# A change to a kernel

A Trainium2 kernel in raw Bass. Each change is traced through the code before it is run; then its result is given, and at the end why.

## The inputs

From the reference program:

~~~python
D_MODEL = 1024
BATCH = 1
SEQ = 256
DEPTH = 2
D_MIX = D_MODEL
HEAD_DIM = 64
A_HEADS = 6
A_DIM = A_HEADS * HEAD_DIM
IDX_HEADS = 4
IDX_DIM = 64
TOPK_MAX = 256
Q_BLOCK = 128
B_HEADS = 6
B_DK = 64
B_DV = 64
B_DIM = B_HEADS * B_DV
HGRN_CHUNK = 64
C_GROUPS = 4
C_DIM = D_MIX - A_DIM - B_DIM
C_GROUP_DIM = C_DIM // C_GROUPS
C_CHUNK = 128
ROPE_THETA = 10000.0
F_DENSE = 2816
N_EXPERTS = 8
TOP_K = 2
F_EXPERT = 3584
N_DENSE = (DEPTH + 1) // 2
N_MOE = DEPTH // 2
EPS = 1e-6
IN_WIDTHS = (A_DIM, HEAD_DIM, HEAD_DIM, IDX_HEADS * IDX_DIM, IDX_DIM, IDX_HEADS, B_HEADS * B_DK, B_HEADS * B_DK, B_HEADS * B_DV, B_HEADS * B_DV, 2 * C_DIM)
IN_DIM = sum(IN_WIDTHS)
N_MEM = 256
SC_WIDTH = D_MODEL // 2
SC_GROUPS = 8
CONV_K = 3
POOL_WIDTH = D_MODEL // 2
POOL_WINDOWS = (2, 4, 8, 16)
POOL_GROUP = POOL_WIDTH // len(POOL_WINDOWS)
EVEN_IN = 3 * SC_WIDTH + POOL_WIDTH
EVEN_MIX = SC_WIDTH + POOL_WIDTH
ML_HEADS = 4
ML_HEAD_DIM = 128
ML_WIDTH = ML_HEADS * ML_HEAD_DIM
def setup_inputs(seed=0):
    out = dict(first_inputs(seed))
    for name, value in second_inputs(seed + 1).items():
        if name != "x":
            out[name + "_2"] = value
    return out
def setup_inputs(seed=0):
    import zlib
    import numpy as np
    out = dict(_drawn_inputs(seed))
    spreads = {}
    factors = {'hgrn_out_norm': 4.284,
     'gmlp_vnorm_g': 5.027,
     'gmlp_vnorm_b': 3.792,
     'gmlp_b_s': 6.053,
     'norm_xattn_g_2': 8.0,
     'mem_norm_g_2': 5.849,
     'od_q_norm_g_2': 8.0,
     'od_kv_norm_g_2': 8.0,
     'od_ml_norm_g_2': 3.313}
    for name, (base, spread) in spreads.items():
        noise = np.random.default_rng([zlib.crc32(name.encode()), seed]).standard_normal(out[name].shape)
        drawn = base * np.exp(spread * noise) if base else spread * noise
        out[name] = __import__('jax').numpy.asarray(drawn.astype(out[name].dtype))
    for name, factor in factors.items():
        out[name] = (out[name] * factor).astype(out[name].dtype)
    return out
~~~

## The kernel

This version passes the check below. Parts that the changes do not touch are left out, as marked.

~~~python
from contextlib import ExitStack
import numpy as np
import concourse.bass as bass
from concourse import mybir
F32 = mybir.dt.float32
R32 = mybir.dt.float32r
I32 = mybir.dt.int32
U8 = mybir.dt.uint8
ALU = mybir.AluOpType
ACT = mybir.ActivationFunctionType
AX = mybir.AxisListType.X
P = 128
S = 256
NT = S // P
D = 1024
KD = D // P
HD = 64
A_HEADS, IDX_HEADS, TOPK = 6, 4, 64
B_HEADS, PAIRS = 6, 3
CHUNK = 64
# ... lines 21 to 23 left out
F_DENSE, F_EXPERT, N_EXP = 2816, 3584, 8
FT = 256
# ... lines 26 to 32 left out
RING = 6
SLOT = 2048
LOAD = 32
# ... lines 36 to 68 left out
def signal(eng, ins, sem, value):
    ins.then_inc(sem, 1)
    eng.wait_ge(sem, value)
# ... lines 72 to 74 left out
    at, before = 0, {}
    for name, times in events.items():
        before[name] = at
# ... lines 78 to 80 left out
def r32(ap):
    return bass.AP(tensor=ROUNDED[ap.tensor.name], offset=ap.offset, ap=ap.ap)
def high(ap):
    return r32(ap).bitcast(F32)
def product(pe, out, a, b, start, stop):
    pe.matmul(out, r32(a[0]), r32(b[1]), start=start, stop=False, skip_group_check=True)
    pe.matmul(out, r32(a[1]), r32(b[0]), start=False, stop=False, skip_group_check=True)
    return pe.matmul(out, r32(a[0]), r32(b[0]), start=False, stop=stop, skip_group_check=True)
def rows_view(ap):
    return ap.rearrange("(k p) n -> p k n", p=P)
def job(core, loads, release):
    j = len(core.jobs)
    core.jobs.append((loads, release))
    return j
def chunks(ap, k, w):
    return ap[:, 0:k * w].rearrange('p (k w) -> p k w', k=k)
def gemm_jobs(core, view, col, w, k, release, early=None):
# ... lines 98 to 109 left out
        last = k0 + kk == k
# ... lines 111 to 114 left out
    for off, k, w, src in loads:
# ... lines 116 to 119 left out
def proj(core, name, src, waits, tiles, hi, ready=None, beside=None):
# ... lines 121 to 174 left out
    bank = c.pb[4 + 2 * (tl['t'] % 2) + half]
# ... lines 176 to 179 left out
def proj_split_act(c, act, st, j, kk, w, s):
    wait_job(c, act, j)
    H = len(st['hi'])
# ... lines 183 to 211 left out
    before = None
# ... lines 213 to 220 left out
        before = tl
# ... lines 222 to 230 left out
        for half in range(2):
# ... lines 232 to 240 left out
    before = None
# ... lines 242 to 251 left out
        before = tl
# ... lines 253 to 257 left out
    last = st['tiles'][-1]['t'] + 1
# ... lines 259 to 294 left out
        dve.tensor_scalar(c.xn[:, n, :], st['src'][:, n, :], c.rstd[:, n:n + 1], None, ALU.mult)\
# ... lines 296 to 307 left out
        both = c.hL[:, 2 * j:2 * j + 2, :]
# ... lines 309 to 312 left out
                o = dve.tensor_scalar(c.hL[:, kc, :], src, st['scale'](kc), st['shift'](kc), ALU.mult, ALU.add)
# ... lines 314 to 317 left out
                o = dve.scalar_tensor_tensor(r32(c.hL[:, kc, :]), src, st['scale'](kc), high(c.hT[:, kc, :]),
                                             ALU.mult, ALU.subtract)
# ... lines 320 to 360 left out
def ffn_stage(core, gate_view, up_view, up_col, down_view, gated, k):
    st = dict(kind='ffn', k=k, gate=gate_view, up=up_view, up_col=up_col, down=down_view, gated=gated,
              j0=len(core.jobs), steps=F_DENSE // FT, split0=core.n_steps)
# ... lines 364 to 382 left out
def ffn_sp(c, sp, st):
    k, j0, steps = st['k'], st['j0'], st['steps']
# ... lines 385 to 426 left out
        for h, src in enumerate(ada_source(c, st['ada'], part, k)):
# ... lines 428 to 463 left out
def ffn_hi(c, act, st, q, r, m):
    def landed(q, r, m):
# ... lines 466 to 471 left out
def ffn_pe(c, pe, st):
# ... lines 473 to 476 left out
    def gate_up(n, r, q, m):
        if n == 0:
            pe.wait_ge(c.s['gu_lo'], split_value(st, q, m))
        wh, wl = parts(q, r, 4)
        tok = slice(n * P, n * P + P)
        for i in range(4):
            x = 4 * q + i
            if n == 0 and isinstance(m, int) and m == 0:
                sem, v = st['ready'](x)
                pe.wait_ge(c.s[sem], v)
            mm = product(pe, c.pb[4 + n][:, :], (c.hT[:, x, tok], c.hL[:, x, tok]), (wh[:, i, :], wl[:, i, :]),
                         x == 0, x == KD - 1)
        return mm
    def turn(n, m):
        pe.wait_ge(c.s[f'ffn_act{n}'], m + (steps * k + 1))
        for a in range(2):
            mm = pe.transpose(c.pb[6 + n][:, a * P:a * P + P], c.fa[:, n, a * P:a * P + P], c.ident[:, :])
        mm.then_inc(c.s[f'ffn_turned{n}'], 1)
    def down(n, r, m, first, last):
        pe.wait_ge(c.s['down_lo'], split_value(st, 2, m))
        pe.wait_ge(c.s[f'ffn_actT{n}'], m + (steps * k + 1))
        wh, wl = parts(2, r, 2)
        for h in range(2):
            col = slice(h * 512, h * 512 + 512)
            for a in range(2):
                mm = product(pe, c.pb[2 * n + h][:, :], (c.faT[:, n, a, :], c.faL[:, n, a, :]),
                             (wh[:, a, col], wl[:, a, col]), first and a == 0, last and a == 1)
        mm.then_inc(c.s['ffn_down'], 1)
    def body(i, r, m):
        first = i == 0
        if not first:
            pe.wait_ge(c.s['ffn_act0'], m + steps * k)
        gate_up(0, r, 0, m)
        if not first:
            turn(1, m - 1)
        gate_up(0, r, 1, m).then_inc(c.s['ffn_gu'], 1)
        if not first:
            down(1, 1 - r, m - 1, i == 1, False)
        gate_up(1, r, 0, None)
        if st['ada'] is not None and i in (4, 8):
            ada_fold_cols_pe(c, pe, st['ada'], i // 4 - 1, c.pb[6][:, 2 * P:2 * P + 16])
        turn(0, m)
        gate_up(1, r, 1, None).then_inc(c.s['ffn_gu'], 1)
        down(0, r, m, first, i == steps - 1)
# ... lines 521 to 523 left out
def ffn_act(c, act, st):
# ... lines 525 to 528 left out
    def silu(n, m):
# ... lines 530 to 535 left out
    def body(i, r, m):
        more = i != steps - 1
        if i != 0:
            copyT(1, m - 1)
        if more:
            hi(0, 1 - r, m + 1)
        silu(0, m)
        if more:
            hi(1, 1 - r, m + 1)
        hi(2, r, m)
        copyT(0, m)
        silu(1, m)
    ffn_loop(act, st, body)
    copyT(1, steps - 1)
def ffn_dve(c, dve, st):
# ... lines 551 to 557 left out
    def lowT(n, m):
        dve.wait_ge(c.s[f'ffn_T_hi{n}'], m + (steps * k + 1))
        dve.tensor_tensor(r32(c.faL[:, n, :, :]), c.pb[6 + n][:, 0:2 * P].rearrange('p (a t) -> p a t', a=2),
                          high(c.faT[:, n, :, :]), ALU.subtract).then_inc(c.s[f'ffn_actT{n}'], 1)
    def body(i, r, m):
        more = i != steps - 1
        if i != 0:
            lowT(1, m - 1)
        if more:
            lo(0, 1 - r, m + 1)
        mult(0, m)
        if more:
            lo(1, 1 - r, m + 1)
        lo(2, r, m)
        lowT(0, m)
        ffn_ada_dve(c, dve, st, i, False)
        mult(1, m)
        ffn_ada_dve(c, dve, st, i, True)
        if st['ada'] is not None and i in (4, 8):
            ada_cols_dve(c, dve, st['ada'], i // 4 - 1, c.pb[6][:, 2 * P:2 * P + 16])
# ... lines 578 to 591 left out
ADA_PARTS = ((0, 1), (3, 4), (2, 5))
ADA_COLS = 2 * D
# ... lines 594 to 603 left out
    return dict(kind='ada', k=layer, part=part, own=[ada_job(core, layer, part, k) for k in range(KD)])
def ada_add(c, dve, layer, part, k, w):
    n = ada_number(layer, part, k)
    if k == 0:
        if n:
            dve.wait_ge(c.s['ada_folded'], n // KD)
        ins = dve.tensor_scalar(c.ada[:, :], w, c.condT[:, k:k + 1], None, ALU.mult)
    else:
        dve.wait_ge(c.s['ada_sum'], n)
        ins = dve.scalar_tensor_tensor(c.ada[:, :], w, c.condT[:, k:k + 1], c.ada[:, :], ALU.mult, ALU.add)
    ins.then_inc(c.s['ada_sum'], 1)
# ... lines 615 to 617 left out
def ada_fold_cols_pe(c, pe, layer, part, out):
    pe.wait_ge(c.s['ada_sum'], ada_number(layer, part, KD))
    for u in range(ADA_COLS // P):
        mm = pe.matmul(out[:, u:u + 1], c.ada[:, u * P:u * P + P], c.ones[:, 0:1], start=True, stop=True)
    mm.then_inc(c.s['ada_folded'], 1)
def ada_fold_rows_pe(c, pe, layer, banks):
    pe.wait_ge(c.s['ada_sum'], ada_number(layer, 2, KD))
    for i, bank in enumerate(banks):
        mm = pe.matmul(bank, c.ones[:, 0:P], c.ada[:, i * 512:i * 512 + 512], start=True, stop=True)
    mm.then_inc(c.s['ada_folded'], 1)
def ada_cols_dve(c, dve, layer, part, src):
    dve.wait_ge(c.s['ada_folded'], 3 * layer + part + 1)
    lo = 16 * part
    bias = COL2['b_ada'] + 48 * layer + 8 * ADA_PARTS[part][0]
# ... lines 632 to 636 left out
def ada_rows_dve(c, dve, layer, banks):
    dve.wait_ge(c.s['gate_bias'], 32 * (layer + 1))
    dve.wait_ge(c.s['ada_folded'], 3 * layer + 3)
    for i, bank in enumerate(banks):
        row = c.grow[:, i // 2, (i % 2) * 512:(i % 2) * 512 + 512]
        dve.tensor_tensor(row, row, bank, ALU.add).then_inc(c.s['ada_rows'], 1)
# ... lines 643 to 656 left out
def setup_act(c, act):
# ... lines 658 to 665 left out
    act.activation(c.condT[:, :], c.pb[5][:, 0:KD], ACT.Silu).then_inc(c.s['cond_ready'], 1)
# ... lines 667 to 719 left out
def setup_angles(c, dve):
# ... lines 721 to 728 left out
    turn = 2 * np.pi
# ... lines 730 to 764 left out
def setup_pe(c, pe):
    pe.wait_ge(c.s['consts_ready'], 1)
    pe.wait_ge(c.s['cond_loaded'], 16)
    pe.transpose(c.pb[5][:, 0:KD], c.crow, c.ident[0:KD, 0:KD]).then_inc(c.s['setup_turned'], 1)
# ... lines 769 to 790 left out
def attend_pe(c, pe, a):
    H = a['heads']
# ... lines 793 to 796 left out
        for bank, rows in enumerate(a['banks']):
# ... lines 798 to 820 left out
def attend_dve(c, dve, a):
    H = a['heads']
# ... lines 823 to 829 left out
        for bank, rows in enumerate(a['banks']):
# ... lines 831 to 838 left out
        dve.tensor_scalar(c.nmx[:, 0:H], c.mx[:, 0:H], -a['scale'], None, ALU.mult)\
# ... lines 840 to 858 left out
def attend_act(c, act, a):
    H = a['heads']
# ... lines 861 to 910 left out
def dsa_dve(c, dve, st):
# ... lines 912 to 935 left out
    for n in range(NT):
# ... lines 937 to 940 left out
        for h in range(IDX_HEADS):
# ... lines 942 to 944 left out
            else:
                ins = dve.scalar_tensor_tensor(score, r, c.iw[:, n, h:h + 1], score, ALU.mult, ALU.add)
                if h < IDX_HEADS - 1:
                    c.vstep(ins)
        ins.then_inc(c.s['dsa_score'], 1)
    for n in range(NT):
# ... lines 951 to 953 left out
        src = score
# ... lines 955 to 961 left out
        c.vstep(dve.tensor_scalar(sel, score, thr, None, ALU.is_gt, ALU.add, accum_out=c.cnt[:, 0:1]))
# ... lines 963 to 967 left out
        dve.tensor_scalar(sel, sel, 1.0, -NEG, ALU.subtract, ALU.mult).then_inc(c.s['dsa_sel'], 1)
# ... lines 969 to 1002 left out
def dsa_act(c, act, st):
# ... lines 1004 to 1010 left out
    for n in range(NT):
# ... lines 1012 to 1014 left out
        for g in range(2):
            ins = act.activation(rel[:, 2 * g:2 * g + 2, 0:s],
                                 c.pb[2 * n + g][:, :].rearrange('p (u s) -> p u s', s=S)[:, :, 0:s],
                                 ACT.Relu, scale=HD ** -0.5)
        ins.then_inc(c.s['dsa_rel'], 1)
# ... lines 1020 to 1031 left out
    b.D = [zT[:, 2 * w:3 * w], zT[:, 3 * w:4 * w]]
# ... lines 1033 to 1040 left out
def hgrn_dve(c, dve, st):
# ... lines 1042 to 1045 left out
    def to_act(ins, sem='hg_gate'):
        ins.then_inc(c.s[sem], 1)
# ... lines 1048 to 1076 left out
    def diff(lv):
        Dn = h.D[lv % 2]
        B = HG_LEVELS[lv]
        if B == 'cross':
            d4 = Dn.rearrange('p (a c t) -> p a c t', a=PAIRS, c=4)
            half = [P, PAIRS, 2, CHUNK]
            last = b4[:, :, :, CHUNK - 1:CHUNK]
# ... lines 1084 to 1087 left out
            ins = dve.tensor_tensor(d4[:, :, 3, :], b4[:, :, 3, :], last[:, :, 2, :].broadcast_to(one), ALU.add)
        elif B == CHUNK:
# ... lines 1090 to 1092 left out
            ins = dve.tensor_copy(dv[:, :, B:2 * B], bv[:, :, B:2 * B])
        else:
            dv, bv = by_block(Dn, B), by_block(h.b, B)
            nb = S * PAIRS // (2 * B)
            ins = dve.tensor_tensor(dv, bv, bv[:, :, B - 1:B].broadcast_to([P, nb, 2 * B]), ALU.subtract)
        ins.then_inc(c.s['hg_diff'], 1)
    def queries_keys(lv):
        B = P if HG_LEVELS[lv] == 'cross' else HG_LEVELS[lv]
# ... lines 1101 to 1108 left out
    def take(lv):
        for g, (glv, n) in enumerate(groups):
# ... lines 1111 to 1113 left out
            for par in range(2):
                src = c.pb[2 * (g % 4) + par][:, 0:3 * P].rearrange('p (m t) -> p m t', t=P)
                if lv == 0:
                    dst = h.cross[:, par * 3 * P:(par + 1) * 3 * P].rearrange('p (m t) -> p m t', t=P)
                    ins = dve.tensor_copy(dst, src)
                else:
                    mask = c.lmask[:, lv - 1, :].unsqueeze(1).broadcast_to([P, 3, P])
                    ins = dve.copy_predicated(c.AT[:, n, 3 * par:3 * par + 3, :], mask, src)
# ... lines 1122 to 1145 left out
def hgrn_act(c, act, st):
    k = st['k']
    h = hg_buffers(c)
    def log_one_plus(buf, n_in, n_out):
        act.wait_ge(c.s['hg_gate'], n_in)
        signal(act, act.activation(buf, buf, ACT.Exp, scale=-1.0), c.s['hg_log_e'], c.n_log_e + 1)
        c.n_log_e += 1
        act.activation(buf, buf, ACT.Ln, bias=1.0).then_inc(c.s['hg_log'], 1)
    g0, l0 = (0, 0) if k == 0 else (2, 2)
    log_one_plus(h.D[0], g0 + 1, l0 + 1)
    if k:
        log_one_plus(c.lbe[:, :], g0 + 2, l0 + 2)
        act.wait_ge(c.s['hg_gate'], g0 + 3)
        for p in range(PAIRS):
            v = slice(p * S, p * S + S)
            ins = act.activation(h.k[:, v], h.k[:, v], ACT.Exp, bias=c.lbl[:, p:p + 1])
        ins.then_inc(c.s['hg_log'], 1)
# ... lines 1163 to 1166 left out
    for lv in range(HG_EXPS):
        B = P if HG_LEVELS[lv] == 'cross' else HG_LEVELS[lv]
# ... lines 1169 to 1181 left out
def hgrn_pe(c, pe, st):
    k = st['k']
    h = hg_buffers(c)
    for g, (lv, n) in enumerate(hg_groups()):
# ... lines 1186 to 1195 left out
        for par in range(2):
            half = slice(HD * par, HD * par + HD)
# ... lines 1198 to 1230 left out
def gmlp_dve(c, dve, st):
# ... lines 1232 to 1245 left out
    for n in range(NT):
        dve.wait_ge(c.s['gm_mixed'], 2 * k + n + 1)
        for g in range(4):
            bs = COL2['gmlp_b_s'] + 4 * k + g
            u = c.z[:, n, Z_UV + 64 * g:Z_UV + 64 * g + 64]
            ins = dve.scalar_tensor_tensor(c.mix[:, n, 768 + 64 * g:832 + 64 * g], c.pb[2 + n][:, 64 * g:64 * g + 64],
                                           c.col2[:, bs:bs + 1], u, ALU.add, ALU.mult)
        ins.then_inc(c.s['mix_ready'], 1)
# ... lines 1254 to 1269 left out
def turn_pe(c, pe, st):
    for sem, v in st['ready']:
        pe.wait_ge(c.s[sem], v)
    for b, chunks in enumerate(st['banks']):
# ... lines 1274 to 1276 left out
        mm.then_inc(c.s['turned'], 1)
def turn_act(c, act, st):
    for b, chunks in enumerate(st['banks']):
        m = len(chunks)
        act.wait_ge(c.s['turned'], st['b0'] + b + 1)
        act.activation(r32(c.hT[:, chunks[0]:chunks[0] + m, :]), c.pb[b][:, 0:m * S].rearrange('p (m t) -> p m t', t=S),
                       ACT.Copy).then_inc(c.s['turn_hi'], 1)
def turn_dve(c, dve, st):
    for b, chunks in enumerate(st['banks']):
# ... lines 1286 to 1288 left out
        dve.tensor_tensor(r32(c.hL[part]), c.pb[b][:, 0:m * S].rearrange('p (m t) -> p m t', t=S), high(c.hT[part]),
                          ALU.subtract).then_inc(c.s['turn_lo'], 1)
# ... lines 1291 to 1293 left out
def even_dve(c, dve, st):
# ... lines 1295 to 1317 left out
    for b in range(2):
# ... lines 1319 to 1325 left out
        dve.tensor_tensor(r32(lo), lo, high(hi), ALU.subtract).then_inc(c.s['ev_mixT'], 1)
# ... lines 1327 to 1329 left out
        mm = pe.matmul(c.pb[g // 2][:, (g % 2) * S:(g % 2) * S + S], c.wpool[:, g, :], c.L[:, g * S:g * S + S],
                       start=True, stop=True)
# ... lines 1332 to 1341 left out
    return dict(kind='xa', att=attend_plan(core, a))
# ... lines 1343 to 1353 left out
def mlstm_dve(c, dve, st):
# ... lines 1355 to 1357 left out
    H = ML_HEADS
# ... lines 1359 to 1372 left out
    dve.wait_ge(c.s['ml_tensor'], ML_TENSOR['turned'] + 1)
    signal(dve, dve.tensor_copy(c.gcols[:, :], c.pb[1][:, 0:4 * H]), c.s['ml_vector'], ML_VECTOR['cols'] + 1)
    w = c.PT[:, 0:3 * H * P].rearrange('p (x h t) -> p x h t', x=3, h=H)
    for x, (m, n) in enumerate(ML_TILES):
        for h in range(H):
            row = c.pb[2 + h // 2][:, (h % 2) * S + n * P:(h % 2) * S + n * P + P]
            a = c.gcols[:, m * H + h:m * H + h + 1]
            if m == n:
                ins = dve.scalar_tensor_tensor(w[:, x, h, :], row, a, c.maskK[:, :], ALU.add, ALU.min)
            else:
                ins = dve.tensor_scalar(w[:, x, h, :], row, a, 0.0, ALU.add, ALU.min)
        ins.then_inc(c.s['ml_vector'], 1)
# ... lines 1385 to 1391 left out
    sums = c.pb[1][:, 0:NT * H]
# ... lines 1393 to 1395 left out
    for n in range(NT):
        bank = c.pb[0 if n == 0 else 7]
# ... lines 1398 to 1416 left out
def mlstm_act(c, act, st):
# ... lines 1418 to 1420 left out
    act.activation(r[:, 2, :], r[:, 2, :], ACT.Ln, bias=1.0).then_inc(c.s['ml_scalar'], 1)
# ... lines 1422 to 1427 left out
    act.activation(em, em, ACT.Exp, scale=-1.0).then_inc(c.s['ml_scalar'], 1)
# ... lines 1429 to 1434 left out
def mlstm_pe(c, pe, st):
    H = ML_HEADS
# ... lines 1437 to 1453 left out
        mm = pe.matmul(c.pb[2 + h // 2][:, (h % 2) * S:(h % 2) * S + S], c.selT[0:H, h, :], c.grows[:, 5, :],
                       start=True, stop=True)
    mm.then_inc(c.s['ml_tensor'], 1)
    pe.wait_ge(c.s['ml_vector'], ML_VECTOR['cols'] + 1)
    for n in range(NT):
        pe.wait_ge(c.s['ml_vector'], ML_VECTOR['sw'] + (1 if n == 0 else 3))
        bank = c.pb[0 if n == 0 else 7]
# ... lines 1461 to 1485 left out
def mla_in_dve(c, dve, st):
# ... lines 1487 to 1497 left out
    dve.tensor_tensor(r32(c.hL[:, 0:5, :]), c.hL[:, 0:5, :], high(c.rT[:, 0:5, :]), ALU.subtract).then_inc(c.s['la_ready'], 1)
# ... lines 1499 to 1518 left out
    return dict(kind='mla', evacuated=ready, att=attend_plan(core, a))
# ... lines 1520 to 1534 left out
def mla_evacuate(c, eng, par):
    for b in range(par, 8, 2):
        n, what, h0 = b // 4, (b // 2) % 2, 4 * (b % 2)
        eng.wait_ge(c.s['la_T'], b + 1)
        src = c.pb[b][0:QKW, :].rearrange('p (h t) -> p h t', h=4)
        dst = c.zT[0:QKW, 8 * what + h0:8 * what + h0 + 4, n * P:n * P + P]
        ins = eng.tensor_copy(dst, src) if par else eng.activation(dst, src, ACT.Copy)
        ins.then_inc(c.s['la_T_' + 'ab'[par]], 1)
# ... lines 1543 to 1557 left out
MOE_STEPS = F_EXPERT // FT
MO_TENSOR = in_order(logits=1, counts=1, rows=1, spread=8, summed=1)
MO_VECTOR = in_order(logit_less=1, chosen=1, slots=1, rows_in=1, spread_in=8)
def moe_stage(core):
    st = dict(kind='moe', j0=len(core.jobs), split0=core.n_steps)
    core.n_steps += MOE_STEPS * N_EXP
    assert MOE_STEPS % 2 == 0
    for e in range(N_EXP):
# ... lines 1566 to 1577 stand in the diff
        w = w.rearrange('p (k s n) -> p k s n', k=4, s=2)
        for s, view in enumerate((c.moe_gate, c.moe_up)):
            sp.dma_start(w[:, :, s, :], view[:, bass.ds(e * KD + 4 * q, 4), bass.ds(i * FT, FT)]).then_inc(sem, 16)
    else:
        w = w.rearrange('p (k n) -> p k n', k=2)
        for a in range(2):
            sp.dma_start(w[:, a:a + 1, :], c.moe_down[:, bass.ds(m * 2 + a, 1), :])\
              .then_inc(sem, 16)
def moe_pass_sp(c, sp, st, p):
    j0 = st['j0']
# ... lines 1588 to 1598 stand in the diff
        load(2, None, None, 1 - r, m - 1)
    for m in range(3):
        for q in range(2):
            load(q, 0, m, m % 2, m, m < 2)
# ... lines 1603 to 1613 left out
    last = N_EXP * MOE_STEPS - 1
    load(2, None, None, last % 2, last)
def overflow(c, eng, run):
    eng.wait_ge(c.s['me_count'], 1)
    most = eng.value_load(c.count[0:1, 0:1], min_val=0, max_val=S)
    with eng.If(most > P):
        run()
# ... lines 1621 to 1676 stand in the diff
            for a in range(2):
# ... lines 1678 to 1710 stand in the diff
        pe.wait_ge(c.s[sem], v)
    for n in range(NT):
        for i, h in enumerate((c.hL, c.hT)):
            for kc in range(KD):
                mm = pe.matmul(c.pb[0][:, n * N_EXP:n * N_EXP + N_EXP], high(h[:, kc, n * P:n * P + P]),
                               c.wrouter[:, kc, :], start=i + kc == 0, stop=i == 1 and kc == KD - 1)
# ... lines 1717 to 1724 left out
        mm = pe.matmul(c.pb[1][:, 16:16 + N_EXP], c.ones[:, 0:P], c.chosen[:, n, :], start=n == 0, stop=n == NT - 1)
# ... lines 1726 to 1745 left out
                      skip_group_check=True)
    moe_pass_pe(c, pe, st, 0)
    overflow(c, pe, lambda: moe_pass_pe(c, pe, st, 1))
    pe.matmul(c.pb[0][:, 0:S], c.zero[:, 0:P], c.zero[:, :], start=False, stop=True, skip_group_check=True)\
# ... lines 1750 to 1795 stand in the diff
    moe_pass_act(c, act, st, 0)
    overflow(c, act, lambda: moe_pass_act(c, act, st, 1))
def moe_pass_dve(c, dve, st, p):
    E = moe_sems(c, p)
    def one_hot(e1):
        for n in range(NT):
# ... lines 1802 to 1845 stand in the diff
        lg = c.logits[:, n, :]
        c.vstep(dve.tensor_copy(lg, c.pb[0][:, n * N_EXP:n * N_EXP + N_EXP]))
        c.vstep(dve.max(c.top8[:, :], lg))
        sel, eq, pre = c.chosen[:, n, :], c.meq[:, 0:8], c.meq[:, 8:16]
# ... lines 1850 to 1873 left out
    dve.tensor_copy(c.mrows[:, :, :], c.pb[2][0:N_EXP, :].rearrange('p (a t) -> p a t', a=2)).then_inc(c.s['mo_vector'], 1)
# ... lines 1875 to 1892 left out
def make_plan(c):
# ... lines 1894 to 1906 left out
    def norm(src, scale, shift=None, waits=None, mod=0):
        k = number('norm')
        add(dict(kind='norm', k=k, src=src, scale=scale, shift=shift, waits=waits or x_waits(), mod=mod))
# ... lines 1910 to 1954 left out
    add(dict(kind='final', k=0, waits=x_waits(), gain=t['g_final']))
    updates[0] += 1
    add(dict(kind='mem'))
    for l in range(2):
# ... lines 1959 to 1986 left out
        gu = rows_view(t['ffn_w_gate_up_2'][l])
        ffn(gu, gu, F_DENSE, rows_view(t['ffn_w_down_2'][l]), False, h)
    add(dict(kind='final', k=1, waits=x_waits(), gain=t['final_norm_g_2']))
# ... lines 1990 to 1994 left out
    for st, after in zip(stages, stages[1:]):
# ... lines 1996 to 2002 left out
def build(nc, tensors, out, stop=None):
    c = Core()
    c.t = tensors
    with ExitStack() as ctx:
        def sb(name, shape, dt=F32):
            return ctx.enter_context(nc.sbuf_tensor(name, shape, dt))
        def shared(name, shape):
            with nc.sbuf_tensor(name + '_rounded', shape, R32) as rounded:
                ROUNDED[name] = rounded
            return sb(name, shape)
        class Semaphores(dict):
            def __missing__(self, name):
                self[name] = ctx.enter_context(nc.semaphore(name))
                return self[name]
# ... lines 2017 to 2023 stand in the diff
        c.hsplit = (c.hT, c.hL)
        c.zall = shared('z', [P, 3 * SLOT])
        c.z = c.zall[:, 0:NT * IN1].rearrange('p (n f) -> p n f', n=NT)
        c.zT = shared('zT', [P, 16, S])
        c.mix = shared('mix', [P, NT, D])
        c.ring = shared('ring', [P, RING, SLOT])
        c.rT = shared('rT', [P, 7, S])
        c.L = shared('L', [P, 2048])
        c.PT = shared('PT', [P, 2048])
        c.AT = shared('AT', [P, NT, B_HEADS, P])
        c.grow = sb('grow', [P, NT, D])
        c.gain = c.grow[:, 0, :]
# ... lines 2036 to 2042 stand in the diff
        c.mlg, c.gbias = sb('mlg', [P, 512]), sb('gbias', [P, 8])
        c.ident, c.triT = sb('ident', [P, P]), sb('triT', [P, P])
        c.ones, c.zero = sb('ones', [P, S]), sb('zero', [P, S])
        c.maskQ2, c.maskK = sb('maskQ2', [P, 2 * P]), sb('maskK', [P, P])
        c.resume, c.selT = sb('resume', [P, S]), sb('selT', [P, 8, P])
        c.neghalf, c.invf = sb('neghalf', [P, 16]), sb('invf', [P, 32])
# ... lines 2049 to 2065 left out
        zf = c.zall[:, :]
# ... lines 2067 to 2071 left out
        c.prow1, c.prow2, c.crow = zTf[:, 1024:1152], zTf[:, 1152:1280], zTf[0:KD, 1280:1408]
        c.wsraw = zTf[:, 1536:2560].rearrange('p (g s) -> p g s', g=8)
        c.grows = c.rT[0:ML_HEADS, :, :]
        c.mrows = c.rT[0:N_EXP, 0:2, :]
        c.fs = c.L[:, 0:512].rearrange('p (n f) -> p n f', n=NT)
        c.fa = c.L[:, 512:1024].rearrange('p (n f) -> p n f', n=NT)
# ... lines 2078 to 2088 stand in the diff
        zT0, zT1 = zTf[:, 0:SLOT], zTf[:, SLOT:2 * SLOT]
        PTf, Lf = c.PT[:, :], c.L[:, :]
        c.ada_slot = [c.xn[:, :, :].rearrange('p n d -> p (n d)'), zf[:, 2 * SLOT:3 * SLOT]]
        c.hi_in = [PTf, mixf, Lf]
        c.hi_latent = [PTf, zT0, zT1]
        c.hi_out = c.hi_ffn = [PTf, zT0, zT1, mixf, zf[:, 0:SLOT], zf[:, SLOT:2 * SLOT]]
# ... lines 2095 to 2100 left out
        c.turn = dict(b=0)
# ... lines 2102 to 2110 left out
        def _(sp):
            j = 0
            for st in stages:
# ... lines 2114 to 2119 left out
                else:
# ... lines 2121 to 2123 left out
                    for x in mine:
                        assert x == j
                        if j >= RING:
                            sem, v = c.jobs[j - RING][1]
# ... lines 2128 to 2169 left out
PE = dict(norm=norm_pe, proj=proj_pe, dsa=dsa_pe, gmlp=gmlp_pe, hgrn=hgrn_pe, turn=turn_pe, ffn=ffn_pe,
          moe=moe_pe, even=even_pe, xa=xa_pe, mlstm=mlstm_pe, mla_in=mla_in_pe, mla=mla_pe)
# ... lines 2172 to 2192 left out
~~~

## The check

Each version is built for the chip and then run in the instruction-level simulator with its race detector on. The run must end, and the outputs must be finite and agree with the reference within bounds. A version can fail by a data race, a semaphore race, a deadlock, NaN or inf, wrong values, a read of memory that it has not written, or a refusal by the build. The simulator fills memory that was never written with NaN and refuses most reads of bytes that still belong to an earlier tile.

## Change 1, to the kernel above

~~~diff
--- before.py
+++ after.py
@@ -1566,12 +1566,16 @@
         for i in range(MOE_STEPS):
             m = e * MOE_STEPS + i + 1
             for q in range(3):
-                job(core, None, ('me_gu0' if q < 2 else 'me_down0', m))
+                job(core, None, ('me_gu' if q < 2 else 'me_down', m))
     return st
+MOE_COUNTS = dict(onehot=N_EXP, gathered=4 * N_EXP, hTa=4 * N_EXP, hTb=4 * N_EXP, hLe_sum=4 * N_EXP, sums=N_EXP, ye=N_EXP,
+                  scat=N_EXP) | {name: MOE_STEPS * N_EXP for name in
+                                 ('gu', 'down', 'silu', 'act', 'T_hi', 'turned', 'actT')}
 def moe_sems(c, p):
-    E = {name: c.s[name if p == 0 else f'me_{name}1'] for name in ('gu_hi', 'gu_lo', 'down_hi', 'down_lo')}
-    return E | {name: c.s[f'me_{name}{p}'] for name in
-            ('gu', 'down', 'silu', 'act', 'T_hi', 'turned', 'actT', 'onehot', 'gathered', 'hTa', 'hTb', 'sums', 'ye', 'scat', 'hLe_sum')}
+    E = {name: c.s[name if p == 0 else f'again_{name}'] for name in ('gu_hi', 'gu_lo', 'down_hi', 'down_lo')}
+    return E | {name: c.s[f'me_{name}'] for name in MOE_COUNTS}
+def moe_before(p, name):
+    return p * MOE_COUNTS[name]
 def moe_load(c, sp, q, e, i, m, slot, sem):
     w = c.ring[:, slot, :]
     if q < 2:
@@ -1588,11 +1592,11 @@
     E = moe_sems(c, p)
     def load(q, e, i, r, m, first=False):
         if not first:
-            sp.wait_ge(E['gu'] if q < 2 else E['down'], m - 1)
+            sp.wait_ge(E['gu' if q < 2 else 'down'], m + (moe_before(p, 'gu') - 1))
         elif p == 0:
             sem, v = c.jobs[j0 + 3 * r + q - RING][1]
             sp.wait_ge(c.s[sem], v)
-        moe_load(c, sp, q, e, i, m, (j0 + 3 * r + q) % RING, c.again[r] if p else c.landed[(j0 + 3 * r + q) % RING])
+        moe_load(c, sp, q, e, i, m, (j0 + 3 * r + q) % RING, (c.again if p else c.landed)[(j0 + 3 * r + q) % RING])
     def step(e, i, r, m):
         load(0, e, i, r, m)
         load(1, e, i, r, m)
@@ -1621,56 +1625,76 @@
 def moe_sp(c, sp, st):
     moe_pass_sp(c, sp, st, 0)
     def again():
-        for q in (0, 2):
-            sp.wait_ge(c.s['me_gu0' if q == 0 else 'me_down0'], N_EXP * MOE_STEPS)
+        for name in ('gu', 'down'):
+            sp.wait_ge(c.s[f'me_{name}'], N_EXP * MOE_STEPS)
         moe_pass_sp(c, sp, st, 1)
-        sp.wait_ge(c.s['me_gu1'], N_EXP * MOE_STEPS)
-        sp.wait_ge(c.s['me_down1'], N_EXP * MOE_STEPS)
+        for name in ('gu', 'down'):
+            sp.wait_ge(c.s[f'me_{name}'], 2 * N_EXP * MOE_STEPS)
     overflow(c, sp, again)
 def moe_split_value(st, q, m, p):
     return split_value(st if p == 0 else dict(split0=0), q, m)
-def moe_loop(eng, body, end):
-    def expert(e, last):
-        m0 = e * MOE_STEPS
-        with eng.Fori(0, MOE_STEPS // 2 - 1) as it:
+GATHER_STEP = MOE_STEPS - 4
+def moe_experts(eng, expert):
+    with eng.Fori(0, (N_EXP - 2) // 2) as pair:
+        for half in range(2):
+            expert(pair * 2 + half, pair * (2 * MOE_STEPS) + half * MOE_STEPS, half, None)
+    for e in (N_EXP - 2, N_EXP - 1):
+        expert(e, e * MOE_STEPS, e % 2, e)
+def moe_body_loop(eng, body, extra, next_extra, end):
+    def expert(e, m0, half, known):
+        last = known == N_EXP - 1
+        with eng.Fori(1, GATHER_STEP // 2) as it:
             for r in range(2):
-                body(r, m0 + it * 2 + r, 2)
-        for r in range(2):
-            body(r, m0 + (MOE_STEPS - 2 + r), 1 - r if last else 2)
-        end(e, last)
-    with eng.Fori(0, N_EXP - 1) as e:
-        expert(e, False)
-    expert(N_EXP - 1, True)
+                body(r, m0 + it * 2 + r, 2, None)
+        for i in range(GATHER_STEP, MOE_STEPS):
+            ahead = min(2, MOE_STEPS - 1 - i) if last else 2
+            body(i % 2, m0 + i, ahead, None if last else (lambda i=i: extra(e, half, i - GATHER_STEP)))
+        if last:
+            end(e)
+            return
+        body(0, m0 + MOE_STEPS, 2, lambda: next_extra(e, known))
+        body(1, m0 + (MOE_STEPS + 1), 2, None)
+    for r in range(2):
+        body(r, r, 2, None)
+    moe_experts(eng, expert)
+def first_gather(c, g):
+    return c.pb[4 + g][:, 0:S]
+def later_gather(c):
+    return c.pb[7][:, S:2 * S]
 def moe_pass_pe(c, pe, st, p):
     E = moe_sems(c, p)
     G, T = c.pb[6], c.pb[7]
-    def gather(e1, half):
-        pe.wait_ge(E['onehot'], e1)
-        bank = (G, T)[half]
-        for kc in range(4):
+    def gather(e1, g, out, before):
+        if g == 0:
+            pe.wait_ge(E['onehot'], e1 + moe_before(p, 'onehot'))
+        elif before is not None:
+            pe.wait_ge(E['hTb'], before + moe_before(p, 'hTb'))
+        for i in range(2):
+            kc = 2 * g + i
             for n in range(NT):
-                mm = pe.matmul(bank[:, kc * P:kc * P + P], c.xn[:, n, (4 * half + kc) * P:(4 * half + kc) * P + P],
-                               c.onehot[:, n, :], start=n == 0, stop=n == NT - 1)
+                mm = pe.matmul(out[:, i * P:i * P + P], c.xn[:, n, kc * P:kc * P + P], c.onehot[:, n, :],
+                               start=n == 0, stop=n == NT - 1)
         mm.then_inc(E['gathered'], 1)
     def parts(q, r, n):
         slot = ffn_slot(st, q, r)
         return chunks(c.hi_moe[slot], n, SLOT // n), chunks(c.ring[:, slot, :], n, SLOT // n)
-    def gate_up(r, m):
+    def gate_up(half, r, m):
+        hTe, hLe = c.hTe[half], c.hLe[half]
         for q in range(2):
             pe.wait_ge(E['gu_lo'], moe_split_value(st, q, m, p))
             wh, wl = parts(q, r, 4)
             for i in range(4):
                 x = 4 * q + i
-                mm = product(pe, G[:, :], (c.hTe[:, x, :], c.hLe[:, x, :]), (wh[:, i, :], wl[:, i, :]), x == 0, x == KD - 1)
+                mm = product(pe, G[:, :], (hTe[:, x, :], hLe[:, x, :]), (wh[:, i, :], wl[:, i, :]), x == 0, x == KD - 1)
         mm.then_inc(E['gu'], 1)
     def turn(m):
-        pe.wait_ge(E['act'], m + 1)
+        pe.wait_ge(E['act'], m + 1 + moe_before(p, 'act'))
         for a in range(2):
             mm = pe.transpose(T[:, a * P:a * P + P], c.fa[:, 0, a * P:a * P + P], c.ident[:, :])
         mm.then_inc(E['turned'], 1)
     def down(r, m, first, last):
         pe.wait_ge(E['down_lo'], moe_split_value(st, 2, m, p))
-        pe.wait_ge(E['actT'], m + 1)
+        pe.wait_ge(E['actT'], m + 1 + moe_before(p, 'actT'))
         wh, wl = parts(2, r, 2)
         for h in range(2):
             col = slice(h * 512, h * 512 + 512)
@@ -1678,33 +1702,51 @@
                 mm = product(pe, c.pb[4 + h][:, :], (c.faT[:, 0, a, :], c.faL[:, 0, a, :]), (wh[:, a, col], wl[:, a, col]),
                              first and a == 0, last and a == 1)
         mm.then_inc(E['down'], 1)
-    gather(1, 0)
-    gather(1, 1)
-    with pe.Fori(0, N_EXP) as e:
-        m0 = e * MOE_STEPS
-        pe.wait_ge(E['hTb'], e * 2 + 2)
-        gate_up(0, m0)
-        turn(m0)
-        gate_up(1, m0 + 1)
-        down(0, m0, True, False)
-        turn(m0 + 1)
-        with pe.Fori(1, MOE_STEPS // 2) as it:
-            for r in range(2):
-                m = m0 + it * 2 + r
-                gate_up(r, m)
-                down(1 - r, m - 1, False, False)
-                turn(m)
-        last = m0 + (MOE_STEPS - 1)
-        gather(e + 2, 0)
-        down(1, last, False, True)
-        gather(e + 2, 1)
-        pe.wait_ge(E['ye'], e + 1)
-        pe.wait_ge(E['sums'], e + 1)
+    def scatter(e):
+        pe.wait_ge(E['ye'], e + 1 + moe_before(p, 'ye'))
+        pe.wait_ge(E['sums'], e + 1 + moe_before(p, 'sums'))
         for n in range(NT):
             for h in range(2):
                 mm = pe.matmul(c.pb[2 * n + h][:, :], c.combine[:, n * P:n * P + P], c.ye[:, h * 512:h * 512 + 512],
                                start=False, stop=False, skip_group_check=True)
         mm.then_inc(E['scat'], 1)
+    def expert(e, m0, half, known):
+        last = known == N_EXP - 1
+        with pe.Fori(1, GATHER_STEP // 2) as it:
+            for r in range(2):
+                m = m0 + it * 2 + r
+                gate_up(half, r, m)
+                down(1 - r, m - 1, False, False)
+                turn(m)
+        for i in range(GATHER_STEP, MOE_STEPS):
+            g = i - GATHER_STEP
+            gate_up(half, i % 2, m0 + i)
+            down(1 - i % 2, m0 + (i - 1), False, False)
+            if not last:
+                gather(e + 2, g, later_gather(c), e * 4 + (4 + g))
+            turn(m0 + i)
+        if last:
+            down(1, m0 + (MOE_STEPS - 1), False, True)
+            scatter(e)
+            return
+        m1 = m0 + MOE_STEPS
+        pe.wait_ge(E['hTb'], e * 4 + 8 + moe_before(p, 'hTb'))
+        gate_up(1 - half, 0, m1)
+        down(1, m0 + (MOE_STEPS - 1), False, True)
+        turn(m1)
+        gate_up(1 - half, 1, m0 + (MOE_STEPS + 1))
+        scatter(e)
+        down(0, m1, True, False)
+        turn(m0 + (MOE_STEPS + 1))
+    for g in range(4):
+        gather(1, g, first_gather(c, g), None)
+    pe.wait_ge(E['hTb'], 4 + moe_before(p, 'hTb'))
+    gate_up(0, 0, 0)
+    turn(0)
+    gate_up(0, 1, 1)
+    down(0, 0, True, False)
+    turn(1)
+    moe_experts(pe, expert)
 def moe_pe(c, pe, st):
     pe.wait_ge(c.s['late_loaded'], 16 * N_LATE)
     for sem, v in st['hT']:
@@ -1750,46 +1792,45 @@
       .then_inc(c.s['mo_tensor'], 1)
 def moe_pass_act(c, act, st, p):
     E = moe_sems(c, p)
-    def take_gather(e1):
-        for half in range(2):
-            act.wait_ge(E['gathered'], e1 * 2 - 1 + half)
-            for i in range(4):
-                kc = 4 * half + i
-                ins = act.activation(r32(c.hTe[:, kc, :]), c.pb[6 + half][:, i * P:i * P + P], ACT.Identity,
-                                     bias=c.modC[:, 16 + kc:17 + kc], scale=c.modA[:, 8 + kc:9 + kc])
-            ins.then_inc(E['hTa'], 1)
+    def take_gather(e, half, g, src):
+        act.wait_ge(E['gathered'], e * 4 + (g + 1) + moe_before(p, 'gathered'))
+        for i in range(2):
+            kc = 2 * g + i
+            ins = act.activation(r32(c.hTe[half][:, kc, :]), src[:, i * P:i * P + P], ACT.Identity,
+                                 bias=c.modC[:, 16 + kc:17 + kc], scale=c.modA[:, 8 + kc:9 + kc])
+        ins.then_inc(E['hTa'], 1)
     def landed(q, r, m):
         j = st['j0'] + 3 * r + q
         if p == 0:
             act.wait_ge(c.landed[j % RING], (m - r) * (LOAD // 2) + LOAD * (j // RING + 1))
-        elif q < 2:
-            act.wait_ge(c.again[r], (m - r) * (3 * LOAD // 2) + 2 * LOAD)
         else:
-            act.wait_ge(c.again[r], (m - r) * (3 * LOAD // 2) + 3 * LOAD)
+            act.wait_ge(c.again[j % RING], (m - r) * (LOAD // 2) + LOAD)
     def hi(q, r, m):
         split_hi(c, act, st, q, r, m, c.hi_moe, landed, E[split_names(q)[0]])
-    def body(r, m, ahead):
-        act.wait_ge(E['gu'], m + 1)
+    def body(r, m, ahead, extra):
+        act.wait_ge(E['gu'], m + 1 + moe_before(p, 'gu'))
         act.activation(c.fs[:, 0, :], c.pb[6][:, 0:FT], ACT.Silu).then_inc(E['silu'], 1)
         if ahead:
             hi(1, 1 - r, m + 1)
-        act.wait_ge(E['turned'], m + 1)
+        act.wait_ge(E['turned'], m + 1 + moe_before(p, 'turned'))
+        if extra:
+            extra()
         act.activation(r32(c.faT[:, 0, :, :]), c.pb[7][:, 0:2 * P].rearrange('p (a t) -> p a t', a=2), ACT.Copy)\
            .then_inc(E['T_hi'], 1)
         hi(2, r, m)
         if ahead == 2:
             hi(0, r, m + 2)
-    def end(e, last):
-        take_gather(e + 2)
-        act.wait_ge(E['down'], (e + 1) * MOE_STEPS)
+    def take_sum(e, known=None):
+        act.wait_ge(E['down'], (e + 1) * MOE_STEPS + moe_before(p, 'down'))
         for h in range(2):
             ins = act.activation(c.ye[:, h * 512:h * 512 + 512], c.pb[4 + h][:, :], ACT.Copy)
         ins.then_inc(E['ye'], 1)
     hi(0, 0, 0)
     hi(1, 0, 0)
     hi(0, 1, 1)
-    take_gather(1)
-    moe_loop(act, body, end)
+    for g in range(4):
+        take_gather(0, 0, g, first_gather(c, g))
+    moe_body_loop(act, body, lambda e, half, g: take_gather(e + 1, 1 - half, g, later_gather(c)), take_sum, take_sum)
 def moe_act(c, act, st):
     act.wait_ge(c.s['mo_vector'], MO_VECTOR['logit_less'] + 1)
     act.activation(c.mexp[:, :], c.mexp[:, :], ACT.Exp).then_inc(c.s['mo_exp'], 1)
@@ -1802,44 +1843,48 @@
             ins = dve.tensor_tensor(c.onehot[:, n, :], c.slotF2[:, p * P:p * P + P],
                                     c.slots[:, n, bass.ds(e1 - 1, 1)].broadcast_to([P, P]), ALU.is_equal)
         ins.then_inc(E['onehot'], 1)
-    def take_gather(e1):
-        for half in range(2):
-            dve.wait_ge(E['hTa'], e1 * 2 - 1 + half)
-            for i in range(4):
-                kc = 4 * half + i
-                ins = dve.tensor_scalar(c.hLe[:, kc, :], c.pb[6 + half][:, i * P:i * P + P],
-                                        c.modA[:, 8 + kc:9 + kc], c.modC[:, 16 + kc:17 + kc], ALU.mult, ALU.add)
-            signal(dve, ins, E['hLe_sum'], e1 * 2 - 1 + half)
-            v = slice(4 * half, 4 * half + 4)
-            dve.tensor_tensor(r32(c.hLe[:, v, :]), c.hLe[:, v, :], high(c.hTe[:, v, :]), ALU.subtract).then_inc(E['hTb'], 1)
+    def take_gather(e, half, g, src):
+        dve.wait_ge(E['hTa'], e * 4 + (g + 1) + moe_before(p, 'hTa'))
+        hTe, hLe = c.hTe[half], c.hLe[half]
+        for i in range(2):
+            kc = 2 * g + i
+            ins = dve.tensor_scalar(hLe[:, kc, :], src[:, i * P:i * P + P], c.modA[:, 8 + kc:9 + kc],
+                                    c.modC[:, 16 + kc:17 + kc], ALU.mult, ALU.add)
+        signal(dve, ins, E['hLe_sum'], e * 4 + (g + 1 + moe_before(p, 'hLe_sum')))
+        v = slice(2 * g, 2 * g + 2)
+        dve.tensor_tensor(r32(hLe[:, v, :]), hLe[:, v, :], high(hTe[:, v, :]), ALU.subtract).then_inc(E['hTb'], 1)
     def lo(q, r, m):
         a, b = split_names(q)
         split_lo(c, dve, st, q, r, c.hi_moe, E[a], moe_split_value(st, q, m, p), E[b])
-    def body(r, m, ahead):
-        dve.wait_ge(E['silu'], m + 1)
+    def body(r, m, ahead, extra):
+        dve.wait_ge(E['silu'], m + 1 + moe_before(p, 'silu'))
         dve.tensor_tensor(c.fa[:, 0, :], c.fs[:, 0, :], c.pb[6][:, FT:2 * FT], ALU.mult).then_inc(E['act'], 1)
         if ahead:
             lo(1, 1 - r, m + 1)
-        dve.wait_ge(E['T_hi'], m + 1)
+        dve.wait_ge(E['T_hi'], m + 1 + moe_before(p, 'T_hi'))
         dve.tensor_tensor(r32(c.faL[:, 0, :, :]), c.pb[7][:, 0:2 * P].rearrange('p (a t) -> p a t', a=2),
                           high(c.faT[:, 0, :, :]), ALU.subtract).then_inc(E['actT'], 1)
+        if extra:
+            extra()
         lo(2, r, m)
         if ahead == 2:
             lo(0, r, m + 2)
-    def end(e, last):
+    def weigh(e):
         dve.scalar_tensor_tensor(c.combine[:, :], c.slotsB[:, bass.ds(e, 1), :].rearrange('p a t -> p (a t)'),
                                  c.slotP[:, p:p + 1], c.gatesB[:, bass.ds(e, 1), :].rearrange('p a t -> p (a t)'),
                                  ALU.is_equal, ALU.mult).then_inc(E['sums'], 1)
-        take_gather(e + 2)
-        if not last:
+    def weigh_next(e, known):
+        weigh(e)
+        if known is None:
             one_hot(e + 3)
     one_hot(1)
     lo(0, 0, 0)
     lo(1, 0, 0)
     lo(0, 1, 1)
-    take_gather(1)
+    for g in range(4):
+        take_gather(0, 0, g, first_gather(c, g))
     one_hot(2)
-    moe_loop(dve, body, end)
+    moe_body_loop(dve, body, lambda e, half, g: take_gather(e + 1, 1 - half, g, later_gather(c)), weigh_next, weigh)
 def moe_dve(c, dve, st):
     dve.wait_ge(c.s['mo_tensor'], MO_TENSOR['logits'] + 1)
     for n in range(NT):
@@ -2017,7 +2062,7 @@
         c.s = Semaphores()
         c.pb = [ctx.enter_context(nc.psum_tensor(f'bank{i}', [P, 512], F32)) for i in range(8)]
         c.landed = [c.s[f'landed{i}'] for i in range(RING)]
-        c.again = [c.s[f'landed_again{r}'] for r in range(2)]
+        c.again = [c.s[f'landed_again{i}'] for i in range(RING)]
         c.x = sb('x', [P, NT, D])
         c.xn = sb('xn', [P, NT, D])
         c.hT, c.hL = shared('hT', [P, KD, S]), shared('hL', [P, KD, S])
@@ -2036,7 +2081,7 @@
         c.tmp = c.L[:, 1536:2048]
         c.col1, c.col2 = sb('col1', [P, P]), sb('col2', [P, P])
         c.modC, c.modA = sb('modC', [P, 32]), sb('modA', [P, 16])
-        c.condT, c.ada = sb('condT', [P, KD]), sb('ada', [P, ADA_COLS])
+        c.condT, c.ada = sb('condT', [P, KD]), shared('ada', [P, ADA_COLS])
         c.wsT, c.wpool = sb('wsT', [P, 8, P]), sb('wpool', [P, 4, P])
         c.wrouter = sb('wrouter', [P, KD, N_EXP])
         c.onorm, c.vng, c.vnb = sb('onorm', [P, 2, HD]), sb('vng', [P, 2, 256]), sb('vnb', [P, 2, 256])
@@ -2078,11 +2123,12 @@
         c.faT = c.L[:, 1024:1536].rearrange('p (n a t) -> p n a t', n=NT, a=2)
         c.slotsB = zf[:, 0:2048].rearrange('p (e t) -> p e t', e=N_EXP)
         c.gatesB = zf[:, 2048:4096].rearrange('p (e t) -> p e t', e=N_EXP)
-        c.hTe = zf[:, 4096:5120].rearrange('p (k t) -> p k t', k=KD)
+        c.hTe = [zf[:, a:a + D].rearrange('p (k t) -> p k t', k=KD) for a in (2 * SLOT, 2 * SLOT + D)]
         rf = c.rT[:, :, :].rearrange('p m t -> p (m t)')
         c.ye, c.combine = rf[:, 0:D], rf[:, D:D + S]
         c.onehot = rf[:, D + S:D + 2 * S].rearrange('p (n t) -> p n t', n=NT)
-        c.hLe = c.AT[:, :, :, :].rearrange('p n h t -> p (n h t)')[:, 0:KD * P].rearrange('p (k t) -> p k t', k=KD)
+        c.hLe = [a[:, 0:KD * P].rearrange('p (k t) -> p k t', k=KD)
+                 for a in (c.AT[:, :, :, :].rearrange('p n h t -> p (n h t)'), c.ada)]
         c.faL = c.score[:, :, :].rearrange('p n (a t) -> p n a t', a=2)
         mixf = c.mix[:, :, :].rearrange('p n d -> p (n d)')
         hTf, hLf = (b[:, :, :].rearrange('p m t -> p (m t)') for b in c.hsplit)
~~~

### Trace

1. Hunks in order.
 - `moe_stage`, `MOE_COUNTS`, `moe_sems`, `moe_before`: both passes share `me_*` semaphores, and pass 1 adds the pass-0 total. The split semaphores of pass 1 become `again_*`.
 - `load`, `moe_sp`: SP waits are offset, and `c.again` is indexed per ring slot.
 - `moe_experts`, `moe_body_loop`: experts go in pairs, with the first two steps of the next expert pulled in.
 - `moe_pass_pe`: gathers come in four quarters, on banks 4..7 at first and later in `pb[7][:, 256:512]`. The scatter sits between two steps.
 - `moe_pass_act`, `moe_pass_dve`: quarter gathers, with sum, weigh and `one_hot` as extras.
 - `build`: six `again` semaphores, `c.ada` shared, `c.hTe` and `c.hLe` as pairs.

2. Do the totals match `MOE_COUNTS`? MOE_STEPS = 14 and GATHER_STEP = 10.
 - The Python prologue does m = 0, 1. `Fori(1, 5)` does m0+2..m0+9, the static loop m0+10..m0+13, and the tail m0+14, m0+15, which are steps 0 and 1 of the next expert. Pairs 0..2 give e = 0..5, then 6 and 7. Expert 7 stops at m = 111, so there are 112 bodies, `gu`, `turned` and `act` each. Downs: 0 in the prologue, then m-1 through 111, also 112.
 - Gathers: 4 + 7*4 = 32 = 4*N_EXP. `sums` and `ye`: seven extras plus one end, 8. `onehot`: 1, 2, then e+3 for e = 0..5, 8.
 Every pass-1 offset is therefore exact, and each of these semaphores has one incrementing engine.

3. `ahead` at the end: for e = 7, i = 10, 11, 12, 13 give 2, 2, 1, 0. `hi(0, r, m+2)` at i = 11 covers 13, and `hi(1, 1-r, m+1)` at 12 covers 13. Nothing is split twice or left out.

4. Bank 7 holds both the transposes (0:256) and the later gathers (256:512). Can PE write it while ACT or DVE reads it? At i = 10, e = 0, m = 10:
 - `down(9)` waits `actT` 10, so both readers of the transpose for 9 have finished. `gather(2, 0, ...)` has no `hTb` wait, but PE waited `hTb` 4 before `gate_up(0, 0, 0)`, so no gather reader is left.
 - ACT waits `turned` 11, then `gathered` 5, both after PE's last write, and reads the gather, then the transpose. DVE waits `T_hi` 11 and reads the transpose, then waits `hTa` 5 and reads the gather. ACT's reads are over by then.
 - At i = 11 the gather waits `hTb` at e*4 + 4 + 1 = 5, which is quarter 0 consumed. At i = 13 it waits 7. After quarter 3, PE waits e*4 + 8 = 8 before `turn(14)`.
 - For e = 1, quarter 0 relies on that 8. Middle case e = 3: quarter 2 waits 18, that is four experts' 16 plus two.
 The TensorE page of the Trainium skill has matmuls start and complete in program order, so `turned` covers the gather issued before it.

5. A gather's `start` clears bits over the whole bank (Trainium skill, PSUM). Does that spoil a sum? In bank 7 the transpose for m-1 is already read, and within a gather quarter i = 0 finishes n = 0, 1 before i = 1 starts. Banks 0..3 hold the scatter sums and are not named. No open sum shares bank 7.

6. Banks 4 and 5: `first_gather` now uses them. PE waits `onehot` 1 at g = 0, issued by DVE after its routing work, and `hTb` 4 before any `down`. ACT and DVE read each bank in turn by `hTa`, while PE fills other banks. The spread lines are left out; `spread_in` is in `MO_VECTOR`, so it precedes `one_hot(1)` on DVE. At an expert's end, `down(13)` closes the sum, ACT reads after `down` 14 and bumps `ye`; `scatter` waits `ye`, and only then `down(0, m1, True, False)` restarts the banks.

7. Bank 6: `gate_up(1 - half, 1, m0+15)` follows `turn(m1)`, whose `act` 15 wait means that DVE has read bank 6, and ACT before it through `silu`.

8. Does the tail wait in a circle? PE: gate_up 14, down 13, turn 14, gate_up 15, scatter, down 14, turn 15.
 - DVE body 14 gives `act` 15 after `silu` 15, then `lo(1, 1, 15)`, all before `T_hi`. So turn 14 and gate_up 15 can go.
 - ACT body 14 waits `turned` 15, then `take_sum` waits `down` 14, already issued. `T_hi` follows, then DVE's `actT`, `sums`, and `lo(2, 0, 14)`. Scatter and down 14 are fed.
 - SP's load of q0, m = 15 waits `gu` 14; q2, m = 14 waits `down` 13. Both are behind PE. At a gather step, `hTb` for g-1 comes from the previous DVE body.
 No circle.

9. Single buffers overwritten.
 - `fa`: DVE body 15 writes after `silu` 15, behind ACT's `turned` 15 wait, so turn 14 has read it.
 - `faT`: T_hi(m) waits turn(m), which follows down(m-1); at 14 and 15 too.
 - `hi(2, r, m)` comes after `turned` m+1, hence after down(m-2).
 - `ye`, `combine`: e's writes come after gu for steps issued behind scatter e-1.
 - `onehot`: `one_hot(e + 3)` follows DVE's fourth take, after `gathered`.

10. New buffers. `hTe[1]` is `zf` 5120:6144, and `zall` has 3*2048 = 6144. `c.z` reaches into it (2*2884 = 5768) but its printed readers belong to the mixer, earlier. `slotsB` and `gatesB` end at 4096. The list of `hi_moe` is left out; `hTf` and `hLf` stand just before it.
 `hLe[1]` is `c.ada` 0:1024 of 2048. `shared` gives it `ROUNDED['ada']`, so `r32` resolves and both reads and the final write go through the rounded view. Its earlier reader, the fold on PE, is waited by DVE through `ada_folded` in `ada_rows_dve`, and the mixer gate is needed before this stage.
 WAR on `hTe[1 - half]`: expert e-1's last gate_up is behind `gu` in ACT's later bodies.

11. Pass 1. `again[j % RING]`: 32 per load, two steps apart; the wait is 32 at m = r and 64 at m = r+2, matching two DMAs of 16 per load. `gu` waits begin at 112 + m - 1. SP waits 112 on both before reloading, which covers the ring and the high halves. Releases `('me_gu', m)` with m ≤ 112 may be met early in an overflow, but SP leaves `again` only at 224.

12. Could an old name such as `me_scat0` remain in left-out lines? `__missing__` would create it and a wait would hang. The printed lines show none.

13. Forecast: no failure follows from the printed lines. The riskiest new access is DVE's late read of `pb[7][:, 256:512]` against the next PE write; `pe.wait_ge(E['hTb'], ...)` inside `gather` and before `gate_up(1 - half, 0, m1)` closes it. What remains is the left-out tail.

Verdict before the run: it passes the check (chance of passing: 84 in 100).

### Result

The version passed the check.

## Why change 1 passed

A near version failed with a data race:

~~~text
PsumBankConflict: PSUM bank conflict (core 0): Activation READ(bank6) and the earlier PE WRITE(bank6) both use PSUM bank 6, partitions 0-31, and nothing orders them: the earlier instruction is PE instruction #2408 and engine Activation is only synchronized with PE instructions through #2404.
Prior Instruction I-3953 :  PE Matmult out=[dt.float32@bank6_set+384:[[512, 128], [1, 128]]] in=[dt.float32@rT_set+1408:[[1792, 128], [1, 128]], dt.float32@xn_set+1408:[[2048, 128], [1, 128]]] start_tensor_calc=False stop_tensor_calc=True tile_size=(128, 128) tile_position=(0, 0)  update:S[me_gathered0]++1
[cut]
~~~

From that version to this one (the hunks that bear on the fault; 14 others are left out):

~~~diff
--- before.py
+++ after.py
@@ -1655,5 +1659,5 @@
     moe_experts(eng, expert)
 def first_gather(c, g):
-    return c.pb[6 + g // 2][:, (g % 2) * S:(g % 2) * S + S]
+    return c.pb[4 + g][:, 0:S]
 def later_gather(c):
     return c.pb[7][:, S:2 * S]
@@ -1800,25 +1804,23 @@
         if p == 0:
             act.wait_ge(c.landed[j % RING], (m - r) * (LOAD // 2) + LOAD * (j // RING + 1))
-        elif q < 2:
-            act.wait_ge(c.again[r], (m - r) * (3 * LOAD // 2) + 2 * LOAD)
         else:
-            act.wait_ge(c.again[r], (m - r) * (3 * LOAD // 2) + 3 * LOAD)
+            act.wait_ge(c.again[j % RING], (m - r) * (LOAD // 2) + LOAD)
     def hi(q, r, m):
         split_hi(c, act, st, q, r, m, c.hi_moe, landed, E[split_names(q)[0]])
     def body(r, m, ahead, extra):
-        act.wait_ge(E['gu'], m + 1)
+        act.wait_ge(E['gu'], m + 1 + moe_before(p, 'gu'))
         act.activation(c.fs[:, 0, :], c.pb[6][:, 0:FT], ACT.Silu).then_inc(E['silu'], 1)
         if ahead:
             hi(1, 1 - r, m + 1)
-        act.wait_ge(E['turned'], m + 1)
+        act.wait_ge(E['turned'], m + 1 + moe_before(p, 'turned'))
+        if extra:
+            extra()
         act.activation(r32(c.faT[:, 0, :, :]), c.pb[7][:, 0:2 * P].rearrange('p (a t) -> p a t', a=2), ACT.Copy)\
            .then_inc(E['T_hi'], 1)
-        if extra:
-            extra()
         hi(2, r, m)
         if ahead == 2:
             hi(0, r, m + 2)
     def take_sum(e, known=None):
-        act.wait_ge(E['down'], (e + 1) * MOE_STEPS)
+        act.wait_ge(E['down'], (e + 1) * MOE_STEPS + moe_before(p, 'down'))
         for h in range(2):
             ins = act.activation(c.ye[:, h * 512:h * 512 + 512], c.pb[4 + h][:, :], ACT.Copy)
~~~

The delicate place is the first gather. PE issues four quarters back to back, `gather(1, g, first_gather(c, g), None)`, and `before` is `None`, so PE does not wait for a reader between them. `return c.pb[4 + g][:, 0:S]` gives each quarter its own bank (4, 5, 6, 7), so ACT reads one bank while PE writes the next.

The near version had `c.pb[6 + g // 2]`, which put quarters 0 and 1 in the two halves of bank 6. Its message shows this. The PE write is at `bank6_set+384`, which is 256 + 128: quarter 1's second block. It signals `me_gathered0`. ACT is synchronized only through #2404, four matmuls earlier, which is one quarter and likely quarter 0's last. Its bank 6 read is then likely `take_gather` for quarter 0. Disjoint columns do not help: the message and the Trainium skill's PSUM page both count the bank and partitions, not the address.

In later steps the bank is shared on purpose. ACT now runs `extra()` before the `faT` copy that raises `T_hi`, so its gather read of bank 7 ends before DVE, waiting on `T_hi`, reads the transpose there. The near version had the reverse order, a likely ACT against DVE conflict (not run). PE is held by `pe.wait_ge(E['hTb'], before + moe_before(p, 'hTb'))`.

On a chip. No chip run of this version is shown, and a pass in the simulator leaves that open.

The trace in hindsight. Step 6 decided it, with "while PE fills other banks". Step 4 closed bank 7 in the order the code has: ACT reads gather then transpose, DVE follows `T_hi`, then `hTa`.

Step 10 is false at "both reads and the final write go through the rounded view": the subtract reads plain `hLe[:, v, :]`, and only `product` reads it through `r32`. This is harmless. Step 9 is one low at "after `silu` 15": DVE body 15 waits `silu` 16, and it is that count, not 15, that ACT raises behind its `turned` 15 wait. Its conclusion stands.

The counts recompute: 112 bodies, 32 gathers, 8 of `onehot`, `hTb` 18 for e = 3 quarter 2, and `ada` 0:1024 of 2048.

Step 6 (the spread before `one_hot(1)`), step 10 (`hi_moe`, the earlier users of the new buffers) and step 12 (old names) leaned on left-out lines; the pass settles them for the checked run in the simulator. Whether the overflow branch was taken in that run is not printed.

To carry over. When a gather is cut into pieces signalled one by one, check that a piece being read shares no 32-partition quadrant of a PSUM bank, whatever its columns, with the piece the producer writes next without a wait. Check too that two engines reading one 32-partition quadrant of one bank are ordered, as here by a semaphore.
